# A change to a kernel

A Trainium2 kernel in Tile. Each change is traced through the code before it is run; then its result is given, and at the end why.

## The inputs

From the reference program:

~~~python
D_MODEL = 1024
BATCH = 1
SEQ = 2048
DEPTH = 1
SSM_WIDTH = D_MODEL // 2
SSM_GROUP = 16
SSM_GROUPS = SSM_WIDTH // SSM_GROUP
SSM_STATE = 64
ATTN_HEADS = 8
ATTN_HEAD_DIM = 64
ATTN_WIDTH = ATTN_HEADS * ATTN_HEAD_DIM
Q_BLOCK = 128
LN_EPS = 1e-5
DEEPNORM_ALPHA = (2.0 * DEPTH) ** 0.25
DEEPNORM_BETA = (8.0 * DEPTH) ** -0.25
IN_SPLITS = (SSM_WIDTH, SSM_WIDTH, ATTN_WIDTH, ATTN_WIDTH, ATTN_WIDTH, ATTN_HEADS,
             ATTN_WIDTH, D_MODEL, D_MODEL)
IN_COLS = sum(IN_SPLITS)
kernel_name = "hybrid_s5_fox_gated_deepnorm"
~~~

The reference program's inputs, by name, type and shape:

~~~text
x: float32 [1, 2048, 1024]
c: float32 [1, 1024]
w_ada: float32 [1, 1024, 3072]
b_ada: float32 [1, 3072]
w_in: float32 [1, 1024, 5128]
b_f: float32 [1, 8]
lam_re: float32 [1, 32, 64]
lam_im: float32 [1, 32, 64]
log_dt: float32 [1, 32]
ssm_b_re: float32 [1, 32, 64, 16]
ssm_b_im: float32 [1, 32, 64, 16]
ssm_c_re: float32 [1, 32, 16, 64]
ssm_c_im: float32 [1, 32, 16, 64]
ssm_d: float32 [1, 512]
w_glu: float32 [1, 512, 1024]
w_proj_ssm: float32 [1, 512, 1024]
w_proj_attn: float32 [1, 512, 1024]
w_out: float32 [1, 1024, 1024]
ln_g: float32 [1, 1024]
ln_b: float32 [1, 1024]
~~~

## The kernel

This version passes the check below. Parts that the changes do not touch are left out, as marked.

~~~python
from contextlib import ExitStack
import concourse.bass as bass
import concourse.tile as tile
from concourse import mybir
from concourse._compat import with_exitstack
from concourse.masks import make_identity
F32 = mybir.dt.float32
F32R = mybir.dt.float32r
I32 = mybir.dt.int32
AF = mybir.ActivationFunctionType
ALU = mybir.AluOpType
AX = mybir.AxisListType
PSUM = bass.MemoryType.PSUM
S = 2048
D = 1024
NW = 4
WT = 512
KD = D // 128
NG = 32
GH = 16
CL = 8
NCH = S // CL
CW = WT // CL
NH = 8
DH = 64
ALPHA = 2.0 ** 0.25
EPS = 1e-5
NEG = 1.0e30
PI_2 = 1.5707963267948966
PI_A = 1.5703125
PI_B = 4.837512969970703e-4
PI_C = 7.549790126404332e-8
PKN = 163
C_XS, C_ZS, C_Q, C_K, C_V, C_F, C_ZA, C_GS, C_GA = 0, 512, 1024, 1536, 2048, 2560, 2568, 3080, 4104
class Model:
    LAT = 70.0
    def __init__(self):
        self.t = dict(pe=0.0, dve=0.0, act=0.0, pool=0.0, sp=0.0, dma=0.0)
        self.wr, self.ac = {}, {}
        self.slots, self.count = {}, {}
        self.held = []
    def tile(self, pool, shape, dtype, tag=None, bufs=1, name=None):
        if tag is None:
            return pool.tile(shape, dtype, name=name)
        n = self.count.get((id(pool), tag), 0)
        self.count[id(pool), tag] = n + 1
        key = (id(pool), tag, n % bufs)
        old = self.slots.get(key)
        if old is not None:
            self.settle((), (old,))
        t = pool.tile(shape, dtype, tag=tag, bufs=bufs, name=name)
        self.slots[key] = t.tensor.name
        self.ac[t.tensor.name] = {"sp" if e == "in" else e: end for e, end in self.ac.get(old, {}).items()}
        return t
    @staticmethod
    def aps(kw):
        rd, wt = [], []
        for k, v in kw.items():
            if isinstance(v, bass.AP) and v.space != bass.MemoryType.DRAM:
                (wt if k in ("out", "accum_out") else rd).append(v.tensor.name)
        return rd, wt
# ... lines 62 to 101 left out
        by = n * o.shape[0] * 4
# ... lines 103 to 118 left out
    def settle(self, rd, wt):
        for h in [h for h in self.held if any(n in h[2] for n in rd) or any(n in h[1] or n in h[2] for n in wt)]:
            if h in self.held:
                self.release(h)
    def release(self, h):
        self.held.remove(h)
        h[3]()
    def flush(self, now):
        for h in [h for h in self.held if h[0] <= now]:
            self.release(h)
    def merge(self, streams):
        live = [[g, 0.0] for g in streams]
        def pump(e):
            try:
                e[1] = next(e[0])
            except StopIteration:
                live.remove(e)
# ... lines 136 to 152 left out
class Engine:
    def __init__(self, model, name, eng):
        self.m, self.name, self.eng = model, name, eng
    def __getattr__(self, op):
        fn = getattr(self.eng, op)
        def call(**kw):
            self.m.settle(*self.m.aps(kw))
            self.m.run(self.name, op, kw)
            return fn(**kw)
        return call
    def when(self, **kw):
        d = self.m.deps(self.name, kw)
        return d if self.name in ("pe", "sp") else max(d, self.m.t[self.name])
    def soon(self, op, **kw):
        yield self.when(**kw)
        getattr(self, op)(**kw)
    def later(self, op, **kw):
        rd, wt = self.m.aps(kw)
        self.m.settle(rd, wt)
        self.m.held.append((self.m.deps(self.name, kw), rd, wt, lambda: getattr(self, op)(**kw)))
@with_exitstack
def hybrid_layer(ctx: ExitStack, tc: tile.TileContext, x, c, w_ada, b_ada, w_in, b_f, lam_re, lam_im,
# ... lines 175 to 177 left out
    M = Model()
    T = M.tile
    pe, dve, act, pool, sp = (Engine(M, n, e) for n, e in (
        ("pe", nc.tensor), ("dve", nc.vector), ("act", nc.scalar), ("pool", nc.gpsimd), ("sp", nc.sync)))
    def scratch(name, shape):
        if scr is not None and name in scr:
            return scr[name]
        return nc.dram_tensor(name, shape, F32, kind="Internal").ap()
    x_sc = scratch("x_sc", (512, CL, NCH))
    y_sc = scratch("y_sc", (512, CL, NCH))
# ... lines 188 to 197 left out
    h_sc = scratch("h_sc", (512, S))
    ms_sc = scratch("ms_sc", (D, S))
    oz_sc = scratch("oz_sc", (512, S))
    def pl(es, name, bufs=1, **kw):
        return es.enter_context(tc.tile_pool(name=name, bufs=bufs, reuse_waits="tile", **kw))
    def pround(o, i):
        pool.tensor_scalar(out=o, in0=i, scalar1=1.0, scalar2=1.0, op0=ALU.mult, op1=ALU.mult)
    def f32(t):
        return t.bitcast(F32)
# ... lines 207 to 209 left out
    ident = const.tile([128, 128], F32, name="ident")
    maskb = const.tile([128, 128], F32, name="maskb")
    mods = const.tile([128, 24], F32, name="mods")
    cact = const.tile([128, KD], F32, name="cact")
    bt = const.tile([128, 24], F32, name="bt")
# ... lines 215 to 222 left out
    fz = stg.tile([128, 16, 8], F32, name="fz")
    bfb = stg.tile([128, 8], F32, name="bfb")
    utp = pl(esl, "ut01")
    uh = [[utp.tile([128, WT], F32R, name=f"uh{w}_{k}") for k in range(KD)] for w in range(2)]
    ul = [[utp.tile([128, WT], F32R, name=f"ul{w}_{k}") for k in range(KD)] for w in range(2)]
# ... lines 228 to 231 left out
    def ps_tile(n=[0]):
        n[0] += 1
        tag, bufs = (("acc", 1) if n[0] % 4 == 0 else ("sc", 3))
        return T(psp, [128, 512], F32, tag=tag, bufs=bufs, name="pp")
    def pt_tile():
        return T(psp, [128, 512], F32, tag="pt", bufs=2, name="pt")
    def bg_tile():
        return T(psp, [128, 512], F32, tag="bg", bufs=2, name="bg")
    def load_wide(col, n):
        raw = T(wpa, [128, KD, 264], F32, tag="raw", bufs=1, name="raw")
        sp.later("dma_start", out=raw[:, :, 0:n], in_=w_in2[:, col:col + n].rearrange("(k p) n -> p k n", p=128))
        return raw
    def split_wide(raw, n):
        hi = T(wpa, [128, KD, 264], F32R, tag="hi", bufs=2, name="hi")
        lo = T(wpa, [128, KD, 264], F32R, tag="lo", bufs=2, name="lo")
        for k0 in range(0, KD, 2):
            s = (slice(None), slice(k0, k0 + 2), slice(0, n))
            pround(hi[s], raw[s])
            pool.tensor_sub(out=lo[s], in0=raw[s], in1=f32(hi[s]))
        return hi, lo
# ... lines 252 to 265 left out
    done = dict(ln=[0] * NW, mods=False, tr=0, xl=4, lo=0)
    def until(f):
        return lambda: 0.0 if f() else None
    def modulation():
        cth = adp.tile([128, KD], F32, name="cth")
        acc = adp.tile([128, 2 * D], F32, name="acc")
# ... lines 272 to 287 left out
    def column_sums(acc, n, c0):
        for g in range(n // 512):
            ps = ps_tile()
            yield pe.when(out=ps, in_=acc)
            for i in range(4):
                pe.transpose(out=ps[:, i * 128:(i + 1) * 128], in_=acc[:, (4 * g + i) * 128:(4 * g + i + 1) * 128],
                             identity=ident)
            o = mods[:, c0 + 4 * g:c0 + 4 * g + 4]
            dve.tensor_reduce(out=o, in_=ps.rearrange("p (a b) -> p a b", b=128), axis=AX.X, op=ALU.add)
        e = c0 + n // 128
        dve.tensor_add(out=mods[:, c0:e], in0=mods[:, c0:e], in1=bt[:, c0:e])
    def load_ada(k):
        wt = T(adp, [128, 2 * D], F32, tag="wada", bufs=4, name="wada")
        sp.later("dma_start", out=wt, in_=w_ada[0][k * 128:(k + 1) * 128, 0:2 * D])
        wts.append(wt)
    wts, xq, lo_q = [], [], []
    def load_x(i):
        xt = T(lnp, [128, D], F32, tag="xt", bufs=5, name="xt")
        sp.later("dma_start", out=xt, in_=x2[i * 128:(i + 1) * 128, :])
        xq.append(xt)
# ... lines 308 to 330 left out
    def modulated():
        for u in range(8):
# ... lines 333 to 335 left out
            for k2 in range(0, KD, 2):
# ... lines 337 to 344 left out
                if u >= 4 and len(uh) < 4:
                    esad.close()
                    utq = pl(esl, "ut23")
                    for w_ in range(2, 4):
                        uh.append([utq.tile([128, WT], F32R, name=f"uh{w_}_{k}") for k in range(KD)])
                        ul.append([utq.tile([128, WT], F32R, name=f"ul{w_}_{k}") for k in range(KD)])
# ... lines 351 to 376 left out
        raw = load_wide(C_XS + 256, 256)
        yield sp.when(out=raw)
        ws.append(split_wide(raw, 256))
        wx = [(ws[0], 0), (ws[0], 128), (ws[1], 0), (ws[1], 128)]
        raw = load_wide(C_V, 256)
# ... lines 382 to 430 left out
    sp.dma_start(out=cact, in_=c[0].rearrange("(k p) -> p k", p=128))
# ... lines 432 to 434 left out
    sp.dma_start(out=bt, in_=b_ada[0].rearrange("(k p) -> p k", p=128))
    for k in range(4):
        load_ada(k)
    sp.dma_start(out=bfb, in_=b_f.to_broadcast([128, 8]))
# ... lines 439 to 441 left out
    def load_narrow(col):
        raw = T(wpb, [128, KD, 128], F32, tag="raw", bufs=2, name="raw")
        sp.later("dma_start", out=raw, in_=w_in2[:, col:col + 128].rearrange("(k p) n -> p k n", p=128))
        return raw
    def split_narrow(raw):
        hi = T(wpb, [128, KD, 128], F32R, tag="hi", bufs=2, name="hi")
        lo = T(wpb, [128, KD, 128], F32R, tag="lo", bufs=2, name="lo")
        for k0 in (0, 4):
            pround(hi[:, k0:k0 + 4], raw[:, k0:k0 + 4])
            pool.tensor_sub(out=lo[:, k0:k0 + 4], in0=raw[:, k0:k0 + 4], in1=f32(hi[:, k0:k0 + 4]))
        return hi, lo
    def projections():
        jobs = []
        for kind, col, n in (("k", C_K, 4), ("q", C_Q, 4), ("zs", C_ZS, 4), ("za", C_ZA, 4),
                             ("gs", C_GS, 8), ("ga", C_GA, 8)):
            for m in range(n):
                jobs.append((kind, m, col + 128 * m))
        raws = {2: load_narrow(jobs[2][2]), 3: load_narrow(jobs[3][2])}
        ws = {2: split_narrow(raws.pop(2))}
        for j, (kind, m, col) in enumerate(jobs):
# ... lines 462 to 467 left out
            for w in range(NW):
                ps = ps_tile()
                for kt in range(KD):
                    a, b = hi[:, kt, c0:c0 + 128], lo[:, kt, c0:c0 + 128]
                    yield pe.when(out=ps, a=a, b=b)
                    pe.matmul(out=ps, lhsT=a, rhs=uh[w][kt], start=(kt == 0), stop=False)
                    pe.matmul(out=ps, lhsT=a, rhs=ul[w][kt], start=False, stop=False)
                    pe.matmul(out=ps, lhsT=b, rhs=uh[w][kt], start=False, stop=(kt == KD - 1))
                if w == 0 and j + 1 in raws:
                    ws[j + 1] = split_narrow(raws.pop(j + 1))
                tk = slice(w * WT, (w + 1) * WT)
                if kind in "qk":
                    sc = 0.125 if kind == "q" else 1.0
                    dst = q_sc if kind == "q" else k_sc
                    st = T(stg, [128, 2, 512], F32, tag="st", bufs=2, name="st")
                    act.activation(out=st[:, 0].bitcast(F32R), in_=ps, func=AF.Copy, scale=sc)
                    dve.scalar_tensor_tensor(out=st[:, 1].bitcast(F32R), in0=ps, scalar=sc, in1=st[:, 0],
                                             op0=ALU.mult, op1=ALU.subtract)
                    sp.later("dma_start", out=dst[:, m * 128:(m + 1) * 128, tk].rearrange("a c t -> c a t"), in_=st)
                else:
                    st = T(stg, [128, 2, 512], F32, tag="st", bufs=2, name="st")
                    act.activation(out=st[:, 0], in_=ps, func=AF.Tanh, scale=0.5)
                    dst = {"za": za_sc, "zs": zs_sc, "gs": gs_sc, "ga": ga_sc}[kind]
                    if kind[0] == "z":
                        dve.scalar_tensor_tensor(out=st[:, 1], in0=st[:, 0], scalar=1.0, in1=ps, op0=ALU.add,
                                                 op1=ALU.mult)
                    sp.later("dma_start", out=dst[m * 128:(m + 1) * 128, tk], in_=st[:, int(kind[0] == "z")])
            if j == 1:
                M.flush(float("inf"))
# ... lines 497 to 499 left out
    def forget_bias():
        with ExitStack() as es:
# ... lines 502 to 504 left out
            ab, e, s, s2, r = (fp.tile([128, n], F32, name=f"f{i}") for i in range(5))
            yield from act.soon("activation", out=ab, in_=z, func=AF.Abs)
            yield from act.soon("activation", out=e, in_=ab, func=AF.Exp, scale=-1.0)
            yield from dve.soon("tensor_scalar", out=s, in0=e, scalar1=2.0, scalar2=None, op0=ALU.add)
            dve.reciprocal(out=s, in_=s)
# ... lines 510 to 519 left out
            one = fp.tile([8, 512], F32, name="fone")
            nc.vector.memset(one, 1.0)
            prev = None
            for w in range(NW):
# ... lines 524 to 527 left out
                row = fp.tile([8, 512], F32, name=f"frow{w}")
                kw = dict(out=row, data0=one, data1=ps[0:8, :], op0=ALU.mult, op1=ALU.add,
                          initial=0.0 if prev is None else prev[:, 511:512])
                yield from dve.soon("tensor_tensor_scan", **kw)
                sp.later("dma_start", out=f_sc[:, w * WT:(w + 1) * WT], in_=row)
                prev = row
            yield sp.when(in_=prev)
            M.flush(float("inf"))
    def gate():
        with ExitStack() as es:
            gp = pl(es, "gp", side="right")
            acc = gp.tile([128, D], F32, name="gacc")
            for k in range(KD):
                wt = T(gp, [128, D], F32, tag="wg", bufs=2, name="wg")
                yield sp.when(out=wt)
# ... lines 543 to 550 left out
            dve.tensor_scalar(out=mods[:, 16:24], in0=mods[:, 16:24], scalar1=1.0 / 16.0, scalar2=None, op0=ALU.mult)
            sp.later("dma_start", out=gt_sc[0].rearrange("(k p) -> p k", p=128), in_=mods[:, 16:24])
    def ssm_params():
        with ExitStack() as es:
            p0 = pl(es, "spp", side="right")
            pk = p0.tile([128, NG, PKN], F32, name="pk")
            uv = p0.tile([128, 4, NG], F32, name="uv")
# ... lines 558 to 560 left out
            def t32():
                n_t[0] += 1
                return p.tile([32, 64], F32, name=f"t32_{n_t[0]}")
            lr, li = t32(), t32()
            ldt = p.tile([32, 1], F32, name="ldt")
            sp.dma_start(out=lr, in_=lam_re[0])
            sp.dma_start(out=li, in_=lam_im[0])
            sp.dma_start(out=ldt, in_=log_dt[0].rearrange("(g o) -> g o", o=1))
            yield from act.soon("activation", out=ldt, in_=ldt, func=AF.Exp)
            mag, arg = t32(), t32()
            act.activation(out=mag, in_=lr, func=AF.Exp, scale=ldt)
            dve.tensor_scalar(out=arg, in0=li, scalar1=ldt, scalar2=None, op0=ALU.mult)
            def rnd(o, i, scale):
                dve.tensor_scalar(out=o, in0=i, scalar1=scale, scalar2=12582912.0, op0=ALU.mult, op1=ALU.add)
                dve.tensor_scalar(out=o, in0=o, scalar1=-12582912.0, scalar2=None, op0=ALU.add)
# ... lines 576 to 585 left out
            def horner(o, co):
                dve.tensor_scalar(out=o, in0=r2, scalar1=co[0], scalar2=co[1], op0=ALU.mult, op1=ALU.add)
                for k in co[2:]:
                    dve.tensor_mul(out=o, in0=o, in1=r2)
                    dve.tensor_scalar(out=o, in0=o, scalar1=k, scalar2=None, op0=ALU.add)
# ... lines 591 to 601 left out
            def lin(o, p0_, q0, p1, q1, sub):
                dve.tensor_mul(out=a, in0=p0_, in1=q0)
                dve.tensor_mul(out=b, in0=p1, in1=q1)
                (dve.tensor_sub if sub else dve.tensor_add)(out=o, in0=a, in1=b)
# ... lines 606 to 609 left out
            NP = 21
            Q = p.tile([32, NP, 128], F32, name="Qp")
# ... lines 612 to 635 left out
            def put(o, t, s_lo, s_hi):
                for hf, s in ((0, s_lo), (1, s_hi)):
                    dve.tensor_scalar(out=o[:, hf * 64:(hf + 1) * 64], in0=t, scalar1=s, scalar2=None, op0=ALU.mult)
# ... lines 639 to 647 left out
            Z = p.tile([32, 2, 128], F32, name="Zp")
            put(Z[:, 0, :], cr, 1.0, 1.0)
            put(Z[:, 1, :], ci, -1.0, 1.0)
            for i0 in range(0, NP + 2, 12):
# ... lines 652 to 654 left out
                for i in range(n):
                    src = Q[:, i0 + i, :] if i0 + i < NP else Z[:, i0 + i - NP, :]
                    pe.transpose(out=ps[:, i * 32:(i + 1) * 32], in_=src, identity=ident[0:32, 0:32])
                for i in range(n):
                    q = i0 + i
                    o = pk[:, :, 128 + q] if q < 19 else uv[:, q - 19, :]
                    src = ps[:, i * 32:(i + 1) * 32]
                    yield from act.soon("activation", out=o, in_=src, func=AF.Copy)
                    if q < 8 or 9 <= q < 17:
                        act.activation(out=pk[:, :, 154 - q if q < 8 else 171 - q], in_=src, func=AF.Copy)
            esq.close()
            with ExitStack() as es2:
                pb = pl(es2, "spb", side="right")
                bs = pb.tile([128, NG, GH], F32, name="bs")
                bw = pb.tile([128, NG, GH], F32, name="bw")
                t1 = pb.tile([128, NG, GH], F32, name="t1")
                yield sp.when(out=bs)
                for src, o1, o2 in ((ssm_b_re, bs[0:64], bw[64:128]), (ssm_b_im, bs[64:128], bw[0:64])):
                    for o in (o1, o2):
                        sp.dma_start(out=o, in_=src[0].rearrange("g p h -> p g h"))
                crb = uv[:, 2, :].unsqueeze(2).to_broadcast([128, NG, GH])
                cib = uv[:, 3, :].unsqueeze(2).to_broadcast([128, NG, GH])
# ... lines 677 to 681 left out
                for o, (a_, b_) in ((2, (ssm_c_re, ssm_c_im)), (3, (ssm_c_im, ssm_c_re))):
                    cn = T(pb, [128, 4, 128], F32, tag="cn", bufs=1, name="cn")
                    yield sp.when(out=cn)
                    for src, hf in ((a_, 0), (b_, 1)):
                        sp.dma_start(out=cn[:, :, hf * 64:(hf + 1) * 64],
                                     in_=src[0].rearrange("(t g) h p -> (g h) t p", t=4))
                    ps = pt_tile()
                    yield pe.when(out=ps, in_=cn)
                    for t in range(4):
                        pe.transpose(out=ps[:, t * 128:(t + 1) * 128], in_=cn[:, t, :], identity=ident)
                    act.activation(out=pk[:, :, o * 16:(o + 1) * 16],
                                   in_=ps.rearrange("p (g h) -> p g h", h=GH), func=AF.Copy)
            ta_ = [p0.tile([128, NG, 8], F32, name=f"ta{i}") for i in range(2)]
            u_ = [p0.tile([128, NG], F32, name=f"u{i}") for i in range(2)]
            for cc, ss in ((64, 80), (96, 112)):
# ... lines 697 to 699 left out
                n = 1
                while n < 16:
                    ub = uv[:, 0, :].unsqueeze(2).to_broadcast([128, NG, n])
                    vb = uv[:, 1, :].unsqueeze(2).to_broadcast([128, NG, n])
# ... lines 704 to 721 left out
    def side():
        yield until(lambda: done.get("wide"))
        yield from forget_bias()
        yield from gate()
        yield from ssm_params()
        p = sq["p"] = pl(esss, "ssp", side="right")
        sq["dsk"] = p.tile([16, NG], F32, name="dsk")
        sp.dma_start(out=sq["dsk"], in_=ssm_d[0].rearrange("(g h) -> h g", h=GH))
        sq["kp"] = p.tile([16, 2, 240], F32, name="kp")
        nc.gpsimd.memset(sq["kp"], 0.0)
        sq["sign"] = p.tile([128, 1], F32, name="sgn")
# ... lines 733 to 739 left out
    def stage_l():
        yield until(lambda: sq["ready"])
        p = sq["p"]
        for g in range(NG):
            yield until(lambda: sq["c"] >= g - 3 and sq["x"] >= g - 1)
            pk = T(p, [128, PKN], F32, tag="pk", bufs=4, name="pkg")
            xr = T(p, [128, NCH], F32, tag="xr", bufs=2, name="xr")
            yield sp.when(out=pk, b=xr)
            sp.dma_start(out=pk, in_=pk_sc[g])
            sp.dma_start(out=xr, in_=x_sc[g * GH:(g + 1) * GH].rearrange("h j c -> (h j) c"))
            sq["st"][g] = dict(pk=pk, xr=xr)
    def stage_a():
        yield until(lambda: sq["ready"])
        p, sign = sq["p"], sq["sign"]
        for g in range(NG):
            yield until(lambda: g in sq["st"] and sq["b"] >= g)
            d = sq["st"][g]
            pk = d["pk"]
            ar, ai = pk[:, 128:137], pk[:, 137:146]
            def bc(t, n):
                return t.unsqueeze(2).to_broadcast([128, n, GH])
            def bm(t, n):
                return t.unsqueeze(1).to_broadcast([128, n, GH])
            def gj(t):
                return t.unsqueeze(1).to_broadcast([128, GH, CL])
            def gh(t):
                return t.unsqueeze(2).to_broadcast([128, GH, CL])
            G = T(p, [128, GH, CL], F32, tag="G", bufs=1, name="G")
            t1 = T(p, [128, GH, CL], F32, tag="t1", bufs=1, name="t1")
            CA = T(p, [128, 9, GH], F32, tag="CA", bufs=1, name="CA")
            t2 = T(p, [128, 9, GH], F32, tag="t2", bufs=1, name="t2")
# ... lines 771 to 793 left out
    def stage_b():
        for g in range(NG):
            yield until(lambda: sq["a"] > g and sq["d"] >= g - 1)
            p, d = sq["p"], sq["st"][g]
            ps = bg_tile()
# ... lines 799 to 803 left out
            xl = T(p, [128, NCH], F32R, tag="xl", bufs=2, name="xl")
            yield from act.soon("activation", out=xh, in_=d["xr"], func=AF.Copy)
            so = d["CA"][:, 1:9, :].rearrange("p t h -> p h t")
            ohv, olv = (t.rearrange("p (h t) -> p h t", t=CL) for t in (oh, ol))
            yield pe.when(out=ps, a=d["pk"], b=d["CA"], c=d["G"])
            pe.matmul(out=ps[0:16, 0:128], lhsT=d["pk"][:, 0:16],
# ... lines 810 to 813 left out
            kd = T(p, [16, 128], F32, tag="kd", bufs=1, name="kd")
            act.activation(out=ih, in_=ps[:, 128:256], func=AF.Copy)
            act.activation(out=ohv, in_=so, func=AF.Copy)
            yield dve.when(in_=ps)
            dve.tensor_copy(out=kd, in_=ps[0:16, 0:128])
# ... lines 819 to 829 left out
            tx = T(p, [128, 2, 128], F32, tag="tx", bufs=1, name="tx")
            for j in range(CL):
                o = (CL - 1 - j) * 16
                sp.later("dma_start", out=tx[j:128:CL], in_=k_[:, :, o:o + 128])
            d["tx"] = tx
            sq["b"] = g + 1
            yield until(lambda: sq["t"] > g)
    def stage_t():
        for g in range(NG):
            yield until(lambda: g in sq["st"] and "tx" in sq["st"][g] and sq["d"] >= g - 1)
            p, d = sq["p"], sq["st"][g]
            TT = T(p, [128, 2, 128], F32R, tag="T", bufs=2, name="T")
            tx = d["tx"]
            yield from act.soon("activation", out=TT.rearrange("p a (h t) -> p a t h", h=GH),
                                in_=tx.rearrange("p a (t h) -> p a t h", h=GH), func=AF.Copy)
            d["t"] = (TT[:, 0, :], TT[:, 1, :])
            sq["t"] = g + 1
    def mm3(ps, a, b, start, stop):
        pe.matmul(out=ps, lhsT=a[0], rhs=b[0], start=start, stop=False)
        pe.matmul(out=ps, lhsT=a[0], rhs=b[1], start=False, stop=False)
        pe.matmul(out=ps, lhsT=a[1], rhs=b[0], start=False, stop=stop)
    def swap(o, i):
        yield act.when(out=o, in_=i)
        for a, b in ((0, 64), (64, 0)):
            act.activation(out=o[a:a + 64, :], in_=i[b:b + 64, :], func=AF.Copy)
    def stage_c():
        for g in range(NG):
            yield until(lambda: g in sq["st"] and "x" in sq["st"][g] and "tables" in sq["st"][g])
            p, d = sq["p"], sq["st"][g]
            ps = bg_tile()
            U = ps[:, 0:NCH]
# ... lines 861 to 875 left out
    def stage_r():
        for g in range(NG):
            yield until(lambda: g in sq["st"] and "g" in sq["st"][g])
            p, d = sq["p"], sq["st"][g]
            n = NCH - 1
# ... lines 881 to 891 left out
            sq["r"] = g + 1
            yield from act.soon("activation", out=sh[:, 1:NCH], in_=m1[:, 0:n], func=AF.Copy)
            yield from dve.soon("tensor_sub", out=sl[:, 1:NCH], in0=m1[:, 0:n], in1=f32(sh[:, 1:NCH]))
            d["s"] = (sh, sl)
    def stage_d():
        for g in range(NG):
            yield until(lambda: g in sq["st"] and "s" in sq["st"][g] and "t" in sq["st"][g])
            p, d = sq["p"], sq["st"][g]
            ps = bg_tile()
            Y = ps[:, 0:NCH]
# ... lines 902 to 907 left out
            y2 = T(p, [128, NCH], F32, tag="y2", bufs=2, name="y2")
            yield from act.soon("activation", out=q2, in_=Y, func=AF.Square, scale=0.044715 ** 0.5)
            yield from dve.soon("scalar_tensor_tensor", out=q2, in0=q2, scalar=1.0, in1=Y, op0=ALU.add, op1=ALU.mult)
            yield from act.soon("activation", out=q2, in_=q2, func=AF.Tanh, scale=0.7978845608028654)
            yield from dve.soon("scalar_tensor_tensor", out=y2, in0=q2, scalar=1.0, in1=Y, op0=ALU.add, op1=ALU.mult)
            sp.later("dma_start", out=y_sc[g * GH:(g + 1) * GH].rearrange("h t c -> (h t) c"), in_=y2)
            sq["e"] = g + 1
    at = dict(k={}, v={}, f={}, n=0, q={}, qr=0)
    rounds = [(h, p_) for h in range(NH) for p_ in range(8)]
    RING = 6
    def load_keys():
        h, j = divmod(at["n"], 4)
        at["n"] += 1
        ks = T(at["p"], [128, 512], F32R, tag="ks", bufs=RING, name="ks")
        vs = T(at["p"], [128, 4, 128], F32R, tag="vs", bufs=RING, name="vs")
        fb = T(at["p"], [128, 512], F32, tag="fb", bufs=RING, name="fb")
        tk = slice(j * 512, (j + 1) * 512)
        for a in range(2):
            sp.dma_start(out=f32(ks[a * 64:(a + 1) * 64]), in_=k_sc[a, h * 64:(h + 1) * 64, tk])
        sp.dma_start(out=fb, in_=f_sc[h:h + 1, tk].to_broadcast([128, 512]))
        sp.dma_start(out=f32(vs), in_=v_sc[h, tk, :].rearrange("(n p) e -> p n e", p=128))
        at["k"][h, j], at["v"][h, j], at["f"][h, j] = ks, vs, fb
    def load_q():
        r = at["qr"]
        at["qr"] += 1
        h, p_ = rounds[r]
        qd = T(at["p"], [128, 2, 256], F32R, tag="qd", bufs=3, name="qd")
        for hf in range(2):
            sp.dma_start(out=f32(qd[hf * 64:(hf + 1) * 64]),
                         in_=q_sc[:, h * 64:(h + 1) * 64, p_ * 256:(p_ + 1) * 256].rearrange("a d t -> d a t"))
        at["q"][r] = qd
    esat, esb = ExitStack(), ExitStack()
    def pools():
        nonlocal atp, bgp
        yield until(lambda: done.get("ssm"))
        if stop >= 2:
            at["p"] = pl(esat, "atin", side="right")
            load_keys()
            load_q()
            load_q()
            load_keys()
        yield until(lambda: done.get("proj"))
        M.flush(float("inf"))
        eswb.close()
        esl.close()
        if stop < 2:
            return
        bgp = pl(esb, "bgp")
        atp = pl(esat, "atp", side="right")
        done["at"] = done["bg"] = True
    atp = bgp = None
    NCK = 24
    WR = 10
    ck = dict(tiles={}, used=0, loaded=0)
    def weight_chunks():
        order = [(w_glu, 4 + i // 2 if i % 2 == 0 else i // 2) for i in range(8)]
        order += [(w_proj_ssm, i) for i in range(8)] + [(w_proj_attn, i) for i in range(8)]
        yield until(lambda: done.get("bg"))
        for n, (src, i) in enumerate(order):
            yield until(lambda: n < WR or n - WR in ck["free"])
            raw = T(bgp, [128, 4, 128], F32, tag="wraw", bufs=2, name="wraw")
            yield sp.when(out=raw)
            sp.dma_start(out=raw, in_=src[0][:, i * 128:(i + 1) * 128].rearrange("(k p) n -> p k n", p=128))
            hi = T(bgp, [128, 4, 128], F32R, tag="wh", bufs=WR, name="wh")
            lo = T(bgp, [128, 4, 128], F32R, tag="wl", bufs=WR, name="wl")
            yield from pool.soon("tensor_scalar", out=hi, in0=raw, scalar1=1.0, scalar2=1.0, op0=ALU.mult,
                                 op1=ALU.mult)
            yield from pool.soon("tensor_sub", out=lo, in0=raw, in1=f32(hi))
            ck["tiles"][n] = (hi, lo)
    ck["free"] = set()
    def mm4(ps, n, bh, bl, o=slice(None)):
        hi, lo = ck["tiles"][n]
        for kt in range(4):
            yield until(lambda: len(bl) > kt)
            yield pe.when(out=ps, a=hi, b=lo, c=bh[kt], d=bl[kt])
            pe.matmul(out=ps, lhsT=hi[:, kt, :], rhs=bh[kt][:, o], start=(kt == 0), stop=False)
            pe.matmul(out=ps, lhsT=hi[:, kt, :], rhs=bl[kt][:, o], start=False, stop=False)
            pe.matmul(out=ps, lhsT=lo[:, kt, :], rhs=bh[kt][:, o], start=False, stop=(kt == 3))
    act_in = {}
    def inputs():
        yield until(lambda: done.get("bg"))
        for kind in ("y", "h", "o") if stop > 2 else ("y", "h"):
            for w in range(NW):
                if kind == "h":
                    yield until(lambda: w < done.get("glu", 0))
                if kind == "o":
                    yield until(lambda: done.get("oz", 0) >= w + 1)
                hs, lq = [], []
                act_in[kind, w] = (hs, lq)
                tk = slice(w * WT, (w + 1) * WT)
                for kt in range(4):
                    rv = T(bgp, [128, WT], F32, tag="yr", bufs=2, name="yr")
                    r = slice(kt * 128, (kt + 1) * 128)
                    if kind == "y":
                        rv = rv.rearrange("p (t c) -> p t c", t=CL)
                        src = y_sc[r, :, w * CW:(w + 1) * CW]
                    else:
                        src = (h_sc if kind == "h" else oz_sc)[r, tk]
                    yield sp.when(out=rv)
                    sp.dma_start(out=rv, in_=src)
                    yield until(lambda: done.get("used", 0) >= len(act_in) - 2)
                    hi = T(bgp, [128, WT], F32R, tag="bh", bufs=8, name="bh")
                    lo = T(bgp, [128, WT], F32R, tag="bl", bufs=8, name="bl")
                    hv, lv = hi, lo
                    if kind == "y":
                        hv, lv = (t.rearrange("p (c t) -> p t c", t=CL) for t in (hi, lo))
                    yield from pool.soon("tensor_scalar", out=hv, in0=rv, scalar1=1.0, scalar2=1.0, op0=ALU.mult,
                                         op1=ALU.mult)
                    yield from pool.soon("tensor_sub", out=lv, in0=rv, in1=f32(hi).rearrange("p (c t) -> p t c", t=CL)
                                         if kind == "y" else f32(hi))
                    hs.append(hi)
                    lq.append(lo)
    sides, side_q = [], []
    def load_side():
        kind, w, m = sides.pop(0)
        zt = T(bgp, [128, 512], F32, tag="zt", bufs=3, name="zt")
        r = slice(m * 128, (m + 1) * 128)
        if kind == "o":
            tk = slice(w * 256, (w + 1) * 256)
            sp.later("dma_start", out=zt[:, 0:256], in_=ga_sc[r, tk])
            sp.later("dma_start", out=zt[:, 256:512], in_=ms_sc[r, tk])
        else:
            sp.later("dma_start", out=zt, in_=(zs_sc if kind == "y" else gs_sc)[r, w * WT:(w + 1) * WT])
        side_q.append(zt)
    def next_side():
        while sides and len(side_q) < 2:
            if sides[0][0] == "o" and (done.get("used", 0) < 8 or stop < 3):
                break
            load_side()
        return side_q.pop(0)
    def background():
        sides.extend([("y", w, m) for w in range(NW) for m in range(4)] +
                     [("h", w, m) for w in range(NW) for m in range(8)] +
                     [("o", u, m) for u in range(8) for m in range(8)])
        for w in range(NW):
            yield until(lambda: ("y", w) in act_in)
            bh, bl = act_in["y", w]
            tk = slice(w * WT, (w + 1) * WT)
            for m in range(4):
                zt = next_side()
                pb, pa = bg_tile(), bg_tile()
                yield until(lambda: 2 * m + 1 in ck["tiles"])
                yield from mm4(pb, 2 * m, bh, bl)
                yield from mm4(pa, 2 * m + 1, bh, bl)
                if w == NW - 1:
                    ck["free"] |= {2 * m, 2 * m + 1}
                th = T(bgp, [128, 512], F32, tag="th", bufs=2, name="th")
                act.activation(out=th, in_=pb, func=AF.Tanh, scale=0.25)
                yield dve.when(out=th)
                dve.scalar_tensor_tensor(out=th, in0=th, scalar=1.0, in1=pa, op0=ALU.add, op1=ALU.mult)
                yield from pool.soon("tensor_mul", out=th, in0=th, in1=zt)
                sp.later("dma_start", out=h_sc[m * 128:(m + 1) * 128, tk], in_=th)
            done["used"] = done.get("used", 0) + 1
            M.flush(float("inf"))
            done["glu"] = w + 1
        for w in range(NW):
            yield until(lambda: ("h", w) in act_in)
            bh, bl = act_in["h", w]
            tk = slice(w * WT, (w + 1) * WT)
            for m in range(8):
                zt = next_side()
                ps = bg_tile()
                yield until(lambda: 8 + m in ck["tiles"])
                yield from mm4(ps, 8 + m, bh, bl)
                if w == NW - 1:
                    ck["free"].add(8 + m)
                yield dve.when(out=zt, in_=zt)
                dve.scalar_tensor_tensor(out=zt, in0=zt, scalar=1.0, in1=ps, op0=ALU.add, op1=ALU.mult)
                sp.later("dma_start", out=ms_sc[m * 128:(m + 1) * 128, tk], in_=zt)
            done["used"] += 1
            if w == NW - 1:
                M.flush(float("inf"))
        if stop < 3:
            return
        yield until(lambda: "fin" in done)
        fin = done["fin"]
        for u in range(8):
            w, o = u // 2, slice((u % 2) * 256, (u % 2) * 256 + 256)
            yield until(lambda: ("o", w) in act_in)
            bh, bl = act_in["o", w]
            mg[u] = []
            for m in range(8):
                zt = next_side()
                gt, mt = zt[:, 0:256], zt[:, 256:512]
                ps = bg_tile()
                yield until(lambda: 16 + m in ck["tiles"] and 8 * u + m - MR < done.get("mused", 0))
                yield from mm4(ps[:, 0:256], 16 + m, bh, bl, o)
                mh = T(fin, [128, 256], F32R, tag="mh", bufs=MR, name="mh")
                ml = T(fin, [128, 256], F32R, tag="ml", bufs=MR, name="ml")
                yield dve.when(out=gt, in_=gt)
                dve.scalar_tensor_tensor(out=gt, in0=gt, scalar=1.0, in1=ps[:, 0:256], op0=ALU.add, op1=ALU.mult)
                dve.tensor_add(out=mt, in0=mt, in1=gt)
                yield from act.soon("activation", out=mh, in_=mt, func=AF.Copy)
                yield from dve.soon("tensor_sub", out=ml, in0=mt, in1=f32(mh))
                mg[u].append((mh, ml))
            if u % 2:
                done["used"] += 1
    MR = 12
    mg = {}
    box = {}
    exps = []
    def scores():
        fds = {}
        yield until(lambda: done.get("at"))
        def diag(r):
            h, p_ = rounds[r]
            fd = T(atp, [128, 2, 128], F32, tag="fd", bufs=3, name="fd")
            o = (p_ % 2) * 256
            pool.tensor_add(out=fd, in0=at["f"][h, p_ // 2][:, o:o + 256].rearrange("p (b k) -> p b k", b=2),
                            in1=maskb.unsqueeze(1).to_broadcast([128, 2, 128]))
            fds[r] = fd
        for r, (h, p_) in enumerate(rounds):
            yield until(lambda: done.get("tt", 0) >= r - 2)
            if at["qr"] < min(r + 3, len(rounds)):
                load_q()
            if at["n"] < 4 * NH and at["n"] <= 4 * h + p_ // 2 + 2 and (at["n"] - RING) // 4 < (done.get("tt", 0)) // 8:
                load_keys()
            yield until(lambda: (h, p_ // 2) in at["k"] or keys_wait(r))
            if r not in fds:
                diag(r)
            qd = at["q"].pop(r)
            srow = T(atp, [128, 2, S], F32, tag="srow", bufs=3, name="srow")
            mx = T(atp, [128, 2, 5], F32, tag="mx", bufs=3, name="mx")
# ... lines 1131 to 1136 left out
            for qb in range(2):
                i = 2 * p_ + qb
                slot = 0
                for b in range(nb):
# ... lines 1141 to 1148 left out
                    for c0, c1, bias in ((0, off, fb[:, 0:max(off, 1)]), (off, off + 128, fds[r][:, qb, :])):
                        if c1 > c0 and c1 <= 512:
                            dve.tensor_tensor_reduce(out=srow[:, qb, 512 * b + c0:512 * b + c1], in0=ps[:, c0:c1],
                                                     in1=bias, scale=1.0, scalar=-3.0e38, op0=ALU.subtract,
# ... lines 1153 to 1155 left out
                if qb == 0:
                    nc.gpsimd.memset(srow[:, 0, 128 * (i + 1):128 * (i + 2)], 0.0)
                exps.append((r, qb, i, srow, nm, ls, li, lb))
                if qb == 0 and r + 1 < len(rounds) and (rounds[r + 1][0], rounds[r + 1][1] // 2) in at["f"]:
                    diag(r + 1)
            done["qk"] = r + 1
    def keys_wait(r):
        if (at["n"] - RING) // 4 < done.get("tt", 0) // 8 or at["n"] < RING:
            load_keys()
        return rounds[r][0] * 4 + rounds[r][1] // 2 < at["n"]
    def exponentials():
        while True:
            yield lambda: 0.0 if exps or done.get("qk", 0) == len(rounds) else None
            if not exps:
                return
            r, qb, i, srow, nm, ls, li, lb = exps.pop(0)
            v = srow[:, qb, 0:128 * (i + 1)]
            yield from act.soon("activation", out=v, in_=v, func=AF.Exp, bias=nm[:, qb:qb + 1],
                                accum_out=ls[:, qb:qb + 1])
            if qb:
# ... lines 1176 to 1179 left out
    def weights_times_v():
        for r, (h, p_) in enumerate(rounds):
            yield until(lambda: r in box)
            srow, lb = box.pop(r)
            za = T(atp, [64, 256], F32, tag="za", bufs=2, name="za")
            sp.dma_start(out=za, in_=za_sc[h * 64:(h + 1) * 64, p_ * 256:(p_ + 1) * 256])
            nt = p_ + 1
            pend, t, acc, first = [], 0, None, True
            pt = None
            while t < nt or pend:
                rt = rp = None
                if t < nt and len(pend) < 3:
                    if pt is None:
                        pt = pt_tile().rearrange("p (a b) -> p a b", a=2)
                    rt = pe.when(out=pt, in_=srow)
                if pend:
                    if acc is None:
                        acc = T(psp, [128, 512], F32, tag="acc", bufs=1, name="acc")
                    rp = pe.when(out=acc, a=pend[0][1], b=pend[0][2], c=lb)
                r_ = min(v for v in (rt, rp) if v is not None)
                yield r_
                if rp is None or (rt is not None and rt <= rp):
                    for kt in range(2):
                        for qb in range(2):
                            o = (2 * t + kt) * 128
                            pe.transpose(out=pt[:, kt, qb * 128:(qb + 1) * 128], in_=srow[:, qb, o:o + 128],
                                         identity=ident)
                    ph = T(atp, [128, 2, 256], F32R, tag="ph", bufs=3, name="ph")
                    plo = T(atp, [128, 2, 256], F32R, tag="pl", bufs=3, name="pl")
                    act.activation(out=ph, in_=pt, func=AF.Copy)
                    dve.tensor_sub(out=plo, in0=pt, in1=f32(ph))
                    pend.append((t, ph, plo))
                    t += 1
                    pt = None
                    if t == nt:
                        done["tr"] = r + 1
                else:
                    t_, ph, plo = pend.pop(0)
                    if first:
                        for qb in range(2):
                            pe.transpose(out=acc[0:64, 256 + qb * 128:256 + (qb + 1) * 128], in_=lb[:, qb, :],
                                         identity=ident)
                        first = False
                    for kt in range(2):
                        v = at["v"][h, t_ // 2][:, 2 * (t_ % 2) + kt, :]
                        pe.matmul(out=acc[:, 0:256], lhsT=v, rhs=ph[:, kt, :], start=(t_ == 0 and kt == 0), stop=False)
                        pe.matmul(out=acc[:, 0:256], lhsT=v, rhs=plo[:, kt, :], start=False,
                                  stop=(t_ == nt - 1 and kt == 1))
            done["tt"] = r + 1
            tmp = T(atp, [64, 256], F32, tag="ot", bufs=2, name="ot")
            o = T(atp, [64, 256], F32, tag="oo", bufs=2, name="oo")
            act.activation(out=tmp, in_=acc[64:128, 0:256], func=AF.Copy)
            yield dve.when(in_=tmp)
            dve.tensor_add(out=tmp, in0=acc[0:64, 0:256], in1=tmp)
            dve.tensor_mul(out=o, in0=tmp, in1=acc[0:64, 256:512])
            pool.tensor_mul(out=o, in0=o, in1=za)
            sp.later("dma_start", out=oz_sc[h * 64:(h + 1) * 64, p_ * 256:(p_ + 1) * 256], in_=o)
        M.flush(float("inf"))
        esat.close()
        done["oz"] = NW
    def output():
        yield until(lambda: done.get("oz", 0) == NW)
        fin = pl(ctx_r, "fin")
        done["fin"] = fin
        wo = [[fin.tile([128, KD, 512], F32R, name=f"wo{a}{i}") for i in range(2)] for a in "hl"]
        rows = [fin.tile([128, D], F32, name=n) for n in ("gtb", "lgb", "lbb")]
        for i in range(2):
            for k in range(KD):
                raw = T(fin, [128, 512], F32, tag="wor", bufs=2, name="wor")
                yield sp.when(out=raw)
                sp.dma_start(out=raw, in_=w_out[0][k * 128:(k + 1) * 128, i * 512:(i + 1) * 512])
                yield from act.soon("activation", out=wo[0][i][:, k], in_=raw, func=AF.Copy)
                yield from dve.soon("tensor_sub", out=wo[1][i][:, k], in0=raw, in1=f32(wo[0][i][:, k]))
        for t, src in zip(rows, (gt_sc, ln_g, ln_b)):
            sp.dma_start(out=t, in_=src.to_broadcast([128, D]))
        gtb, lgb, lbb = rows
        done["rows"] = lgb, lbb
        for u in range(8):
            for i in range(2):
                t0 = u * 256 + i * 128
                xt = T(fin, [128, D], F32, tag="xt", bufs=1, name="xt3")
                rt = T(fin, [128, D], F32, tag="rt", bufs=2, name="rt3")
                sp.later("dma_start", out=xt, in_=x2[t0:t0 + 128, :])
                o = slice(i * 128, (i + 1) * 128)
                for hf in range(2):
                    cs = slice(hf * 512, (hf + 1) * 512)
                    ps = T(psp, [128, 512], F32, tag="sc", bufs=3, name="po")
                    for kt in range(KD):
                        yield until(lambda: u in mg and len(mg[u]) > kt)
                        mh, ml = mg[u][kt]
                        yield pe.when(out=ps, a=mh, b=ml, c=wo[0][hf], d=wo[1][hf])
                        pe.matmul(out=ps, lhsT=mh[:, o], rhs=wo[0][hf][:, kt, :], start=(kt == 0), stop=False)
                        pe.matmul(out=ps, lhsT=mh[:, o], rhs=wo[1][hf][:, kt, :], start=False, stop=False)
                        pe.matmul(out=ps, lhsT=ml[:, o], rhs=wo[0][hf][:, kt, :], start=False, stop=(kt == KD - 1))
                        if i and hf:
                            done["mused"] = done.get("mused", 0) + 1
                    dve.tensor_mul(out=rt[:, cs], in0=ps, in1=gtb[:, cs])
                    dve.scalar_tensor_tensor(out=rt[:, cs], in0=xt[:, cs], scalar=ALPHA, in1=rt[:, cs],
                                             op0=ALU.mult, op1=ALU.add)
                tails.append((t0, rt))
    tails = []
    ctx_r = ExitStack()
    def tail():
        for n in range(16):
            yield until(lambda: tails)
            t0, rt = tails.pop(0)
            fin = done["fin"]
            st = T(fin, [128, 2, 6], F32, tag="st3", bufs=2, name="st3")
            mv = T(fin, [128, 1, 2], F32, tag="mv3", bufs=2, name="mv3")
            for hf in range(2):
                yield from dve.soon("bn_stats", out=st[:, hf, :], in_=rt[:, hf * 512:(hf + 1) * 512])
            dve.bn_aggr(out=mv[:, 0, :], in_=st)
            rs, nm = yield from rstd_of(fin, mv, 1)
            lgb, lbb = done["rows"]
            for hf in range(2):
                c = slice(hf * 512, (hf + 1) * 512)
                yield from dve.soon("scalar_tensor_tensor", out=rt[:, c], in0=rt[:, c], scalar=mv[:, 0, 0:1],
                                    in1=lgb[:, c], op0=ALU.subtract, op1=ALU.mult)
                yield from dve.soon("scalar_tensor_tensor", out=rt[:, c], in0=rt[:, c], scalar=rs, in1=lbb[:, c],
                                    op0=ALU.mult, op1=ALU.add)
                sp.later("dma_start", out=out[0, t0:t0 + 128, c], in_=rt[:, c])
    streams = [side(), stage_d(), stage_r(), stage_c(), stage_t(), stage_b(), stage_a(), stage_l(), pools()]
    if stop >= 2:
# ... lines 1303 to 1312 left out
_INS = ['x', 'c', 'w_ada', 'b_ada', 'w_in', 'b_f', 'lam_re', 'lam_im', 'log_dt', 'ssm_b_re', 'ssm_b_im',
        'ssm_c_re', 'ssm_c_im', 'ssm_d', 'w_glu', 'w_proj_ssm', 'w_proj_attn', 'w_out', 'ln_g', 'ln_b']
_OUTS = [((1, S, D), 'float32')]
def kernel(**inputs):
# ... lines 1317 to 1323 left out
    for name in _INS:
        a = _np.ascontiguousarray(inputs[name])
        arrays[f"in_{name}_dram"] = a
        args.append(nc.dram_tensor(f"in_{name}_dram", a.shape, _mybir.dt.from_np(a.dtype), kind="ExternalInput").ap())
    for i, (shape, dtype) in enumerate(_OUTS):
        dt = _mybir.dt.from_np(_np.dtype(dtype))
        args.append(nc.dram_tensor(f"out_{i}_dram", shape, dt, kind="ExternalOutput").ap())
# ... lines 1331 to 1335 left out
~~~

## The check

Each version is built for the chip and then run in the instruction-level simulator with its race detector on. The run must end, and the outputs must be finite and agree with the reference within bounds. A version can fail by a data race, a semaphore race, a deadlock, NaN or inf, wrong values, a read of memory that it has not written, or a refusal by the build. The simulator fills memory that was never written with NaN and refuses most reads of bytes that still belong to an earlier tile. Tile gives a tile its slot at its first write; tiles of one tag take their slots in the order in which the code first writes them, while other ready work may be reordered; a deadlock over slots is found when the kernel is built. The race detector takes semaphore waits and drains, with what follows from them, as order. Queue order serves between TensorE's matmuls and transposes, except in the row-tile case below; on another engine it does not order a compute instruction's write after an earlier compute instruction's read, whatever the distance. It also counts as data races, when nothing orders them, two engines on one PSUM bank and 32-partition quadrant, reads included; two matmuls from different row tiles of one tiling mode into one bank and quadrant; and two Pool instructions in which different Q7 cores both read or both write the same 16 partitions, the cores being counted from each operand's start partition. A wait on an engine's compute instruction covers its earlier compute instructions. Most reads of SBUF or PSUM bytes last written under another tensor's name are refused, padding included.

## Change 1, to the kernel above

~~~diff
--- before.py
+++ after.py
@@ -963,11 +963,18 @@
         order = [(w_glu, 4 + i // 2 if i % 2 == 0 else i // 2) for i in range(8)]
         order += [(w_proj_ssm, i) for i in range(8)] + [(w_proj_attn, i) for i in range(8)]
         yield until(lambda: done.get("bg"))
-        for n, (src, i) in enumerate(order):
+        raws = []
+        def load():
+            if order:
+                src, i = order.pop(0)
+                raw = T(bgp, [128, 4, 128], F32, tag="wraw", bufs=2, name="wraw")
+                sp.later("dma_start", out=raw, in_=src[0][:, i * 128:(i + 1) * 128].rearrange("(k p) n -> p k n", p=128))
+                raws.append(raw)
+        load()
+        for n in range(NCK):
             yield until(lambda: n < WR or n - WR in ck["free"])
-            raw = T(bgp, [128, 4, 128], F32, tag="wraw", bufs=2, name="wraw")
-            yield sp.when(out=raw)
-            sp.dma_start(out=raw, in_=src[0][:, i * 128:(i + 1) * 128].rearrange("(k p) n -> p k n", p=128))
+            load()
+            raw = raws.pop(0)
             hi = T(bgp, [128, 4, 128], F32R, tag="wh", bufs=WR, name="wh")
             lo = T(bgp, [128, 4, 128], F32R, tag="wl", bufs=WR, name="wl")
             yield from pool.soon("tensor_scalar", out=hi, in0=raw, scalar1=1.0, scalar2=1.0, op0=ALU.mult,
@@ -986,37 +993,47 @@
     act_in = {}
     def inputs():
         yield until(lambda: done.get("bg"))
-        for kind in ("y", "h", "o") if stop > 2 else ("y", "h"):
-            for w in range(NW):
-                if kind == "h":
-                    yield until(lambda: w < done.get("glu", 0))
-                if kind == "o":
-                    yield until(lambda: done.get("oz", 0) >= w + 1)
-                hs, lq = [], []
-                act_in[kind, w] = (hs, lq)
-                tk = slice(w * WT, (w + 1) * WT)
-                for kt in range(4):
-                    rv = T(bgp, [128, WT], F32, tag="yr", bufs=2, name="yr")
-                    r = slice(kt * 128, (kt + 1) * 128)
-                    if kind == "y":
-                        rv = rv.rearrange("p (t c) -> p t c", t=CL)
-                        src = y_sc[r, :, w * CW:(w + 1) * CW]
-                    else:
-                        src = (h_sc if kind == "h" else oz_sc)[r, tk]
-                    yield sp.when(out=rv)
-                    sp.dma_start(out=rv, in_=src)
-                    yield until(lambda: done.get("used", 0) >= len(act_in) - 2)
-                    hi = T(bgp, [128, WT], F32R, tag="bh", bufs=8, name="bh")
-                    lo = T(bgp, [128, WT], F32R, tag="bl", bufs=8, name="bl")
-                    hv, lv = hi, lo
-                    if kind == "y":
-                        hv, lv = (t.rearrange("p (c t) -> p t c", t=CL) for t in (hi, lo))
-                    yield from pool.soon("tensor_scalar", out=hv, in0=rv, scalar1=1.0, scalar2=1.0, op0=ALU.mult,
-                                         op1=ALU.mult)
-                    yield from pool.soon("tensor_sub", out=lv, in0=rv, in1=f32(hi).rearrange("p (c t) -> p t c", t=CL)
-                                         if kind == "y" else f32(hi))
-                    hs.append(hi)
-                    lq.append(lo)
+        order = [(kind, w, kt) for kind in (("y", "h", "o") if stop > 2 else ("y", "h")) for w in range(NW)
+                 for kt in range(4)]
+        raws = []
+        def load():
+            kind, w, kt = order.pop(0)
+            rv = T(bgp, [128, WT], F32, tag="yr", bufs=2, name="yr")
+            r = slice(kt * 128, (kt + 1) * 128)
+            if kind == "y":
+                rv = rv.rearrange("p (t c) -> p t c", t=CL)
+                src = y_sc[r, :, w * CW:(w + 1) * CW]
+            else:
+                src = (h_sc if kind == "h" else oz_sc)[r, w * WT:(w + 1) * WT]
+            sp.later("dma_start", out=rv, in_=src)
+            raws.append((kind, w, kt, rv))
+        def there():
+            kind, w, kt = order[0]
+            return kind == "y" or (kind == "h" and w < done.get("glu", 0)) or (kind == "o" and done.get("oz", 0) == NW)
+        while order or raws:
+            while order and len(raws) < 2 and there():
+                load()
+            if not raws:
+                yield until(there)
+                continue
+            kind, w, kt, rv = raws.pop(0)
+            if kt == 0:
+                act_in[kind, w] = ([], [])
+            hs, lq = act_in[kind, w]
+            yield until(lambda: done.get("used", 0) >= len(act_in) - 2)
+            hi = T(bgp, [128, WT], F32R, tag="bh", bufs=8, name="bh")
+            lo = T(bgp, [128, WT], F32R, tag="bl", bufs=8, name="bl")
+            hv, lv, fv = hi, lo, f32(hi)
+            if kind == "y":
+                hv, lv, fv = (t.rearrange("p (c t) -> p t c", t=CL) for t in (hi, lo, f32(hi)))
+            if kind == "y" and w == 0:
+                yield from act.soon("activation", out=hv, in_=rv, func=AF.Copy)
+            else:
+                yield from pool.soon("tensor_scalar", out=hv, in0=rv, scalar1=1.0, scalar2=1.0, op0=ALU.mult,
+                                     op1=ALU.mult)
+            yield from pool.soon("tensor_sub", out=lv, in0=rv, in1=fv)
+            hs.append(hi)
+            lq.append(lo)
     sides, side_q = [], []
     def load_side():
         kind, w, m = sides.pop(0)
@@ -1243,11 +1260,18 @@
         done["fin"] = fin
         wo = [[fin.tile([128, KD, 512], F32R, name=f"wo{a}{i}") for i in range(2)] for a in "hl"]
         rows = [fin.tile([128, D], F32, name=n) for n in ("gtb", "lgb", "lbb")]
+        raws = []
+        def load(n):
+            raw = T(fin, [128, 512], F32, tag="wor", bufs=2, name="wor")
+            sp.later("dma_start", out=raw, in_=w_out[0][(n % KD) * 128:(n % KD + 1) * 128,
+                                                       (n // KD) * 512:(n // KD + 1) * 512])
+            raws.append(raw)
+        load(0)
         for i in range(2):
             for k in range(KD):
-                raw = T(fin, [128, 512], F32, tag="wor", bufs=2, name="wor")
-                yield sp.when(out=raw)
-                sp.dma_start(out=raw, in_=w_out[0][k * 128:(k + 1) * 128, i * 512:(i + 1) * 512])
+                if i * KD + k + 1 < 2 * KD:
+                    load(i * KD + k + 1)
+                raw = raws.pop(0)
                 yield from act.soon("activation", out=wo[0][i][:, k], in_=raw, func=AF.Copy)
                 yield from dve.soon("tensor_sub", out=wo[1][i][:, k], in0=raw, in1=f32(wo[0][i][:, k]))
         for t, src in zip(rows, (gt_sc, ln_g, ln_b)):
~~~

### Trace

1. The hunks, in order.
- `weight_chunks`: the `wraw` DMA (bgp, 2 slots of [128, 4, 128]) moves from `sp.when` plus immediate `sp.dma_start` to a local `load()` with `sp.later`, one chunk ahead. The loop counts `range(NCK)`.
- `inputs`: three nested loops become a list `order` of (kind, w, kt). `yr` (2 slots of [128, 512]) is loaded by `load()`, up to two pending. `act_in[kind, w]` is now made at kt 0 of the consumer. For kind y, w 0, the write of `hv` (`bh`) moves from Pool to ScalarE.
- `output`: the `wor` load (fin, 2 slots of [128, 512]) goes through `load(n)` with `sp.later`, one ahead.

2. Counts in `weight_chunks`. `order` has 8 + 8 + 8 = 24 entries and `NCK = 24`. One `load()` stands before the loop and one in each trip. Trip 0 loads chunk 1 and pops chunk 0. Trip 10 loads 11 and pops 10. Trip 22 loads 23. Trip 23 finds `if order:` false and pops 23. FIFO popping keeps `ck["tiles"][n]` matched to the nth entry. The source slice and rearrange are unchanged.

3. Can the third `wraw` tile be written before the readers of the first are in the program? Chunk 2 is allocated in trip 1, after both `yield from pool.soon(...)` calls of trip 0 have emitted the two reads of raw0. `T` also settles held entries that name the old tile. Nothing else touches it. So the DMA for chunk 2 needs only completed or already emitted Pool work, and no slot wait points forward. Trip 10 waits for chunk 0 in `ck["free"]` with raw10 already loaded; that tile uses `wraw` only, not `wh` or `wl`, so the guard on reusing the latter still precedes their allocation.

4. Can a held load come after its reader? `Engine.__getattr__`'s `call` runs `self.m.settle(*self.m.aps(kw))` before the operation. For `tensor_scalar(in0=raw)` the read list contains raw's name, and `any(n in h[1] or ...)` covers writes while `any(n in h[2] for n in rd)` covers held writers for reads (the tuple is deps, rd, wt, fn, so h[2] is the write list). The DMA is thus emitted first. A rearranged `rv` keeps its tensor, hence its name. `soon` calls `when` before that, whose `deps` body is left out; `background` already calls `dve.when(in_=zt)` on tiles whose `later` load may still be held, so that use occurs in the printed code too.

5. Could `flush` remove an entry twice? It takes a snapshot and calls `release`, which does `self.held.remove(h)`; a nested settle that released a later snapshot entry would raise. That needs two held entries where one writes a tile that the other names. `later` settles its own reads and writes before appending, so such a pair is never held together. The new loads each write a fresh tile and read DRAM, which `aps` skips. No nested removal arises.

6. If `flush` emits held loads out of order, do two slots suffice? For `wraw`, chunk 1 and chunk 2 can both be held in trip 1; raw0's readers are emitted. Whichever is first written takes a free slot and the other takes the remaining one. Chunk 3 is allocated only after raw1's readers, whose call settled raw1. At most two tiles still lack emitted readers. The same count holds for `yr` and `wor`.

7. `inputs`, first trips. `order[0]` is (y, 0, 0); `there()` is true; two loads give raws of length 2. The first is popped, both ops on it are emitted, then the loop loads (y, 0, 2) into slot 0. With the popped tile, two are live. Middle: after (y, 3, 3) is loaded, `order[0]` is (h, 0, 0), and `there()` needs `0 < done["glu"]`. If it is false, the remaining raws are still consumed, then `if not raws: yield until(there)` waits. Last: (o, 3, 3) empties `order`; the `while order or raws` loop consumes what is left, and `there()` is not reached since `order and` stands before it.

8. Does moving `act_in` creation deadlock? The gate is `used >= len(act_in) - 2`. Group y3: length 4, needs 2. Group h0: length 5, needs 3, while its load needs only glu 1. Background processes y2 and y3 from complete lists, so used reaches 3. Group h1: needs 4, all y groups done. Group o0: length 9, needs 7, reached after h2, whose data was delivered before. Group o3: length 12, needs 10, reached after o1. `background` waits `("y", w) in act_in`, then `mm4` waits `len(bl) > kt`; late creation only delays it.

9. Slots of `bh` and `bl`: group g allocates over group g-2. The gate gives used >= g-1, meaning groups 0 to g-2 have all their matmuls emitted. The gate stands before both `T(bgp, ...)` calls. Closed.

10. Are prefetches from DRAM placed after the stores? For h, `done["glu"] = w + 1` comes after `M.flush(float("inf"))`, so every h_sc store of that w is emitted before `load()` may be called. For o, `done["oz"] = NW` follows a full flush in `weights_times_v`, and `there()` asks for exactly NW; the old test was weaker in form but the variable takes no other value. For y, `pools` waits for `ssm` and `proj`, then flushes, then sets `bg`. Delaying a load only places it later. Each of these scratch regions is written once, so no overwrite can pass a held load. Completion is then a dependency on emitted stores, as DMA order needs: the Trainium skill (DMA: Bandwidth & Descriptors) says that sharing a queue does not order them and the completion semaphore does; those waits are generated automatically.

11. The new ScalarE write. `hv` is hi viewed p t c, [128, 8, 64] with element step 8 inside; `rv` is [128, 8, 64], contiguous. Shapes agree. Both are SBUF, start at partition 0, and ScalarE reads and writes SBUF. `AF.Copy` into an F32R tile is already used for `ph` and `xh`. All 512 columns are written before `tensor_sub` reads `fv`, a bitcast view of the same tensor under the same name, so lo is rv minus hi as before whichever engine rounded. The table question: the Trainium skill (ScalarE: Activation LUTs) says copy is in every set. Its Pool neighbours previously included the rounding op; now Pool's subtract waits on ScalarE, a cross-engine dependency on hi that is tracked. The same tile's reuse later by a Pool write waits for TensorE readers and the earlier writer through the slot release.

12. Does `fv` equal the old operand for h and o? `hv, lv, fv = hi, lo, f32(hi)`; yes.

13. `output`: `load(0)`, then i*8+k+1 from 1 to 15 loads under `< 2 * KD`; at 16 none. Total 16 loads, 16 pops. `n % KD`, `n // KD` give k and i: n = 9 gives row block 1, column half 1, matching trip i=1, k=1. wor tile n+2 is allocated after the ScalarE and VectorE reads of tile n. The pool fin opens after `esat.close()`, which follows a flush, so no held entry targets the closed space.

14. Closures: `load` reads `bgp` at call time, after `bg`; `later`'s lambda keeps its own `kw`. The pool sizes and tags are unchanged, so no space growth. How `merge`, `deps` and `run` treat times is left out; order rests on them in the printed lines.

15. Weighing: no fault found. The riskiest new access is the held `yr` load from h_sc, closed by the flush ahead of `done["glu"] = w + 1` and by `call`'s settle ahead of the reader. The new ScalarE write of `hv` is closed by full coverage and tracked dependency. The forecast is a pass, with the residue in unseen scheduling code.

Verdict before the run: it passes the check (chance of passing: 90 in 100).

### Result

The version passed the check.

## Why change 1 passed

A near version deadlocked:

~~~text
DeadlockException: Deadlock detected!
Tile yr_10090 (needed by I-10091, InstDMACopy from kernel.py::161) is waiting for a slot of tag 'yr' (without tag= or offset=, a tile's tag is its name) of pool 'bgp' (bufs=2); all of that tag's slots are held by yr_9745, yr_9980.
If the tiles on a line above must be live at the same time, raise bufs= for their tag or give some of them another tag.
  line 1357, in kernel: with _tile.TileContext(nc) as tc:
~~~

From that version to this one:

~~~diff
--- before.py
+++ after.py
@@ -1018,6 +1018,4 @@
                 continue
             kind, w, kt, rv = raws.pop(0)
-            if order and there():
-                load()
             if kt == 0:
                 act_in[kind, w] = ([], [])
~~~

The place most likely to break is the run-ahead on `yr`, which has `bufs=2`. `while order and len(raws) < 2 and there():` fills the list before `raws.pop(0)`. The popped tile's `activation` or `tensor_scalar`, and its `tensor_sub`, are issued before the loop loads again. At most one popped tile plus one pending tile therefore await readers, which fits two slots.

The near version adds `if order and there():` with `load()` after the pop. One pending tile remains, so this call makes a third, before the popped tile's readers are issued and before `yield until(lambda: done.get("used", 0) >= len(act_in) - 2)`. The message shows the result: DMA I-10091 needs a slot for yr_10090 while yr_9745 and yr_9980 hold both.

Likely the held load was flushed into the program during a yield, ahead of the old tile's readers. SP work behind it, such as `zt` loads or stores, would then be stuck, and those readers would depend on it through `bh`/`bl` reuse. The message does not print that remaining cycle.

The deciding rule comes from the code and the message: with two slots and FIFO popping, the third tile's write must follow the first tile's last reader in a workable order. Other prefetches keep the same count, since `wraw` and `wor` each run one ahead.

On a chip. No chip run of this version is shown, and a pass in the simulator leaves that open.

The trace in hindsight. Steps 6 and 7 decided it: "At most two tiles still lack emitted readers", with (y, 0, 2) loaded only after both operations on the first tile. Recounted: 24 chunks, 16 `wor` loads, and gates needing `used` of 2, 3, 4, 7 and 10 for y3, h0, h1, o0 and o3 all hold. Step 15 ranked the `h_sc` ordering as riskiest, while the near run shows the slot count was the tightest margin. Step 11 leaned on `xh`, whose declaration is left out; of the two tiles it names, only `ph` is printed as F32R, and `TT` and `mh` support the step as well. Step 14 named the unseen `merge`, `deps` and `run`. The pass settles the doubt that their release order might upset the held loads in this build.

To carry over. When a load is moved ahead of its consumer on a tag with two slots, count the popped tile whose readers are not yet issued together with every pending tile. A load placed between the pop and those readers can make three and deadlock the build.
